# A change to a kernel

A Trainium2 kernel in raw Bass. Each change is traced through the code before it is run; then its result is given, and at the end why.

## The inputs

From the reference program:

~~~python
D_MODEL = 1024
BATCH = 1
SEQ = 128
DEPTH = 1
DEC_BATCH = 1
DEC_SEQ = 512
PAST_LEN = 256
GRID_W = 64
MIX_WIDTH = D_MODEL
LRU_WIDTH = MIX_WIDTH // 2
LRU_HEADS = 8
LRU_HEAD_DIM = LRU_WIDTH // LRU_HEADS
LRU_C = 8.0
CONV_W = 4
CONV_PAD_LEFT = 2
RET_WIDTH = MIX_WIDTH - LRU_WIDTH
RET_HEADS = 4
RET_DK = RET_WIDTH // RET_HEADS
RET_DV = RET_WIDTH // RET_HEADS
RET_CHUNK = 64
RET_DECAY_OFFSET_FWD = 5.0
RET_DECAY_OFFSET_BWD = 5.5
ROPE_BASE = 10000.0
IN_PROJ_WIDTH = 2 * LRU_WIDTH + 4 * RET_WIDTH
IN_SPLITS = (LRU_WIDTH, 2 * LRU_WIDTH, 2 * LRU_WIDTH + RET_WIDTH,
             2 * LRU_WIDTH + 2 * RET_WIDTH, 2 * LRU_WIDTH + 3 * RET_WIDTH)
N_EXPERTS = 16
EC_CAPACITY_FACTOR = 2
EXPERT_FF = 2 * D_MODEL
N_MOD = 6
EPS = 1e-6
kernel_name = 'hybrid_rglru_retention_ecmoe_diffusion_step'
~~~

The reference program's inputs, by name, type and shape:

~~~text
x_prompt: float32 [1, 128, 1024]
x_sample: float32 [1, 512, 1024]
c: float32 [1, 1024]
state_lru: float32 [1, 1, 2, 512]
state_ret: float32 [1, 1, 2, 4, 128, 128]
c_ctx: float32 [1024]
ada_w: float32 [1, 1024, 6144]
ada_b: float32 [1, 6144]
norm_mix_pre: float32 [1, 1024]
norm_mix_post: float32 [1, 1024]
norm_ffn_pre: float32 [1, 1024]
norm_ffn_post: float32 [1, 1024]
w_in: float32 [1, 1024, 3072]
conv_w: float32 [1, 4, 512]
conv_b: float32 [1, 512]
lru_wa: float32 [1, 2, 8, 64, 64]
lru_ba: float32 [1, 2, 512]
lru_wi: float32 [1, 2, 8, 64, 64]
lru_bi: float32 [1, 2, 512]
lru_lambda: float32 [1, 2, 512]
w_out: float32 [1, 1024, 1024]
router_w: float32 [1, 1024, 16]
exp_w_gate: float32 [1, 16, 1024, 2048]
exp_w_up: float32 [1, 16, 1024, 2048]
exp_w_down: float32 [1, 16, 2048, 1024]
~~~

## The kernel

This version passes the check below. Parts that the changes do not touch are left out, as marked.

~~~python
from contextlib import ExitStack
import concourse.bass as bass
from concourse import mybir
F32 = mybir.dt.float32
F32R = mybir.dt.float32r
ALU = mybir.AluOpType
ACT = mybir.ActivationFunctionType
AX = mybir.AxisListType
P = 128
D = 1024
KT = D // P
LAT, CTX = 512, 128
TOK = LAT + CTX
TILES = TOK // P
LW = 512
CT = LW // P
HEADS, DK = 4, 128
NEXP = 16
CAP_L, CAP_C = 2 * LAT // NEXP, 2 * CTX // NEXP
SLOTS = CAP_L + CAP_C
FF = 2 * D
NB = FF // 512
EPS = 1e-6
RAW, WS = 4, 3
CH = 2048
ADA_FIRST = [0, 1, 2, 3]
WIN = [1, 0, 2, 3, 4, 5]
ADA_MID = [6, 7, 8, 9]
ADA_GATES = [4, 5, 10, 11]
N_WIN = 2 * len(ADA_FIRST)
N_MID = N_WIN + 2 * len(WIN)
N_GATES = N_MID + 2 * len(ADA_MID)
N_WOUT = N_GATES + 2 * len(ADA_GATES)
N_EXP = N_WOUT + 4
PER_E = 24
N_BODY = N_EXP + 6
DVE_COLS = 1536
S_ABS, S_EXP, S_C8, S_NC8, S_SS, S_RSTD, S_WO, S_X1 = 0, 8, 24, 32, 40, 58, 48, 64
S_FIN, S_MAX, S_SUM, S_REC, S_T, S_ST, S_O = 80, 88, 93, 98, 104, 112, 120
GATES_AT = {0: 0, 2: 1, 4: 2, 5: 3}
C_ID, C_XI, C_ZETA, C_IOTA, C_SELC, C_SELB = 0, 128, 160, 168, 328, 330
C_N = 586
R_C, R_PRE, R_FPRE, R_CW, R_CB, R_BA, R_BI, R_LAM, R_H0, R_ADAB = 0, 16, 24, 32, 48, 52, 60, 68, 76, 84
R_N = 116
def build(nc, x_ctx, x_lat, c, state_lru, state_ret, c_ctx, ada_w, ada_b, norm_mix_pre, norm_mix_post,
          norm_ffn_pre, norm_ffn_post, w_in, conv_w, conv_b, lru_wa, lru_ba, lru_wi, lru_bi, lru_lambda,
          w_out, router_w, exp_gate, exp_up, exp_down, consts, decay, rope, y_ctx, y_lat, new_lru, new_ret):
    ctx = ExitStack()
    sb = lambda n, s, d=F32: ctx.enter_context(nc.sbuf_tensor(n, s, d))
    sem = lambda n: ctx.enter_context(nc.semaphore(n))
    raw = sb("raw", [P, RAW, CH])
    w_hi = sb("w_hi", [P, WS, CH], F32R)
    w_lo = sb("w_lo", [P, WS, CH], F32R)
    act_hi = sb("act_hi", [P, KT * TOK], F32R)
    act_lo = sb("act_lo", [P, KT * TOK], F32R)
    arena = sb("arena", [P, 18944])
    const = sb("const", [P, C_N])
    rows = sb("rows", [P, D])
    cond = sb("cond", [P, KT, 66], F32R)
    par = sb("par", [P, R_N])
    sil = sb("sil", [P, 16])
    modc = sb("modc", [P, 2, 32])
    aff = sb("aff", [P, 2, 2, KT])
    rw = sb("rw", [P, KT, NEXP])
    sp = sb("sp", [P, TILES, 2, NEXP])
    ecol = sb("ecol", [P, TILES, 2])
    gate = sb("gate", [P, 1])
    sm = sb("sm", [P, 128])
    psum = [ctx.enter_context(nc.psum_tensor(f"bank{i}", [P, 512], F32)) for i in range(8)]
    def region(at, *shape):
        n = 1
        for s in shape:
            n *= s
        v = arena[:, at:at + n]
        if len(shape) == 1:
            return v
        names = " ".join("abcd"[:len(shape)])
        return v.rearrange(f"p ({names}) -> p {names}", **{"abcd"[i]: shape[i] for i in range(len(shape))})
    gel = region(0, CT, TOK)
    qT = region(2560, HEADS, TOK)
    kT = region(5120, HEADS, TOK)
    v_t = region(7680, TILES, LW)
    xc = region(10240, CT, TOK)
    sg = region(10240, TILES, LW)
    x_in = region(12800, TILES, D)
# ... lines 86 to 118 left out
    ident = const[:, C_ID:C_ID + P]
    xi = const[:, C_XI:C_XI + 32].rearrange("p (t h d) -> p t h d", t=4, h=HEADS)
    zeta = const[:, C_ZETA:C_ZETA + 8].rearrange("p (h d) -> p h d", h=HEADS)
    iota = const[:, C_IOTA:C_IOTA + 2 * SLOTS].rearrange("p (g s) -> p g s", g=2)
    selc = const[:, C_SELC:C_SELC + 2]
    selb = const[:, C_SELB:C_SELB + 2 * P].rearrange("p (g m) -> p g m", g=2)
    lst = rows[:, 512:768]
    lrow = rows[0:8, 768:896]
    gw = rows[:, :].rearrange("p (k d c j) -> p k d c j", k=2, d=2, c=CT)
    const_in, par_in, x_ld, x_re, rw_in, gw_in, rope_in = map(sem, (
        "const_in", "par_in", "x_loaded", "x_reloaded", "router_in", "lru_gates_in", "rope_in"))
# ... lines 130 to 138 left out
    x_sq, xn_rd, xT_ps, h_tmp, h_hi, h_lo = map(sem, ("x_squares", "xn_ready", "xT_ps", "h_tmp", "h_hi", "h_lo"))
    win_ps, yl_ev, xl_ev, rope_t, qk_rd, qk_ctx, v_ev, g_ev = map(sem, (
        "win_ps", "yl_out", "conv_done", "rope_terms", "qk_ready", "qk_ctx_out", "v_out", "g_out"))
    gt_ps, gt_ev, lr_exp, lr_gx, lr_w, lr_sq, lr_done = map(sem, (
# ... lines 143 to 163 left out
    def block_cols(w, blk, half):
        return w[:, 4 * half:4 * half + 4, blk * 512:(blk + 1) * 512]
    def prologue_source(n):
        if n < N_WIN:
            return block_cols(aw, ADA_FIRST[n // 2], n % 2)
        if n < N_MID:
            return block_cols(wi, WIN[(n - N_WIN) // 2], n % 2)
        if n < N_GATES:
            return block_cols(aw, ADA_MID[(n - N_MID) // 2], n % 2)
        if n < N_WOUT:
            return block_cols(aw, ADA_GATES[(n - N_GATES) // 2], n % 2)
        return block_cols(wo, (n - N_WOUT) // 2, n % 2)
    def expert_source(e, kind, b, half):
        if kind == "d":
            w = exp_down[bass.ds(e, 1), b * 512:(b + 1) * 512, :].rearrange("o (p j) n -> p (o j) n", p=P)
            return w[:, 2 * half:2 * half + 2, :]
        w = {"g": exp_gate, "u": exp_up}[kind]
        w = w[bass.ds(e, 1), :, b * 512:(b + 1) * 512].rearrange("o (k p) n -> p (o k) n", p=P)
        return w[:, 4 * half:4 * half + 4, :]
    def body_chunks(last):
        order = [("u", 1, 0), ("d", 0, 0), ("g", 2, 0), ("u", 2, 0), ("d", 1, 0), ("g", 3, 0), ("u", 3, 0), ("d", 2, 0)]
        if not last:
            order += [("g", 0, 1)]
        order += [("d", 3, 0)]
        if not last:
            order += [("u", 0, 1), ("g", 1, 1)]
        return [(kind, b, half, nxt) for kind, b, nxt in order for half in range(2)]
    FIRST_CHUNKS = [(kind, b, half) for kind, b in (("g", 0), ("u", 0), ("g", 1)) for half in range(2)]
    SCATTER_BANKS = (7, 6, 4, 5, 7, 6, 4, 5, 7, 4)
    SCATTER_AT = {("u", 0, 1): range(0, 4), ("g", 1, 0): range(4, 7), ("g", 1, 1): range(7, 10)}
    def chunk_view(ring, n, cols):
        return ring[:, n % ring.shape[1], :].rearrange("p (k n) -> p k n", n=cols)
    def load(sp_e, n, e, src, cols):
        if n >= RAW or not isinstance(e, int):
            sp_e.wait_ge(lo_pool, e * PER_E + (n - RAW + 1))
            sp_e.wait_ge(lo_dve, e * PER_E + (n - RAW + 1))
        sp_e.dma_start(chunk_view(raw, n, cols), src).then_inc(raw_in[n % RAW], 16)
    def split_hi(act, n, e=0):
        act.wait_ge(raw_in[n % RAW], e * (16 * PER_E // RAW) + 16 * (n // RAW + 1))
        if n >= WS:
            act.wait_ge(w_used, e * PER_E + (n - WS + 1))
        nc.scalar.copy(w_hi[:, n % WS, :], raw[:, n % RAW, :]).then_inc(hi_done, 1)
    def split_lo(eng, who, n, e=0):
        eng.wait_ge(hi_done, e * PER_E + (n + 1))
        ops, done, at = {"dve": (nc.vector, lo_dve, slice(0, DVE_COLS)), "pool": (nc.gpsimd, lo_pool, slice(DVE_COLS, CH))}[who]
        ops.tensor_tensor(w_lo[:, n % WS, at], raw[:, n % RAW, at], w_hi[:, n % WS, at], ALU.subtract).then_inc(done, 1)
    def chunk_ready(pe, n, e=0):
        pe.wait_ge(lo_dve, e * PER_E + (n + 1))
        pe.wait_ge(lo_pool, e * PER_E + (n + 1))
    def used(eng, n, e=0):
        eng.wait_ge(w_used, e * PER_E + (n + 1))
    def ada_chunk(i):
        return (0, N_MID - 8, N_GATES - 16)[i // 4] + 2 * i
    def win_ready(eng, bi, u):
        if u == (CT if bi < 4 else TILES) - 1:
            used(eng, N_WIN + 2 * bi + 1)
        else:
            eng.wait_ge(win_ps, (0, 3, 6, 9, 12, 16)[bi] + u + 1)
    def wout_ready(eng, n2, t):
        if t == TILES - 1:
            used(eng, N_WOUT + 2 * n2 + 1)
        else:
            eng.wait_ge(wo_ps, 4 * n2 + t + 1)
    def three(out, lh, ll, rh, rl, start, stop, **kw):
        nc.tensor.matmul(out, lh, rl, start=start, stop=False, **kw)
        nc.tensor.matmul(out, ll, rh, start=False, stop=False, **kw)
        return nc.tensor.matmul(out, lh, rh, start=False, stop=stop, **kw)
    LAST = NEXP - 1
    block = ctx.enter_context(nc.Block())
    @block.sync
    def _(sync):
        for n in range(N_EXP):
            load(sync, n, 0, prologue_source(n), 512)
        for i, (kind, b, half) in enumerate(FIRST_CHUNKS):
            load(sync, N_EXP + i, 0, expert_source(0, kind, b, half), 512)
        def body(e, last):
            for i, (kind, b, half, nxt) in enumerate(body_chunks(last)):
                load(sync, N_BODY + i, e, expert_source(e + nxt, kind, b, half), D if kind == "d" else 512)
# ... lines 242 to 245 left out
        sync.wait_ge(out_lru, 16)
        sync.wait_ge(out_ret, 16 * 2 * HEADS)
        sync.wait_ge(out_y, 16 * TILES)
    @block.scalar
    def _(act):
        pr = par_rows
        act.dma_start(const[:, :], consts).then_inc(const_in, 16)
        for r0, a in ((R_C, c), (R_C + 8, c_ctx), (R_PRE, norm_mix_pre), (R_FPRE, norm_ffn_pre), (R_CW, conv_w),
                      (R_CB, conv_b), (R_BA, lru_ba), (R_BI, lru_bi), (R_LAM, lru_lambda), (R_H0, state_lru),
                      (R_ADAB, ada_b[0:16, :]), (R_ADAB + 16, ada_b[24:40, :])):
            act.dma_start(pr[r0:r0 + a.shape[0], :], a).then_inc(par_in, 16)
# ... lines 257 to 263 left out
        act.wait_ge(par_rd, 1)
        nc.scalar.activation(sil[:, :], par[:, R_C:R_C + 16], ACT.Silu).then_inc(sil_rd, 1)
        act.wait_ge(lam_abs, 1)
        nc.scalar.activation(sm[:, S_EXP:S_EXP + 8], sm[:, S_ABS:S_ABS + 8], ACT.Exp, scale=-1.0).then_inc(lam_exp, 1)
        act.wait_ge(x_ld, 16 * TILES)
        for t in range(TILES):
            if t:
                act.wait_ge(x_sq, t)
            nc.scalar.activation(junk0, x_in[:, t, :], ACT.Square, accum_out=sm[:, S_SS + t:S_SS + t + 1]).then_inc(x_sq, 1)
        roots = [0]
        def root(at, n=TILES):
            roots[0] += 1
            act.wait_ge(root_in, roots[0])
            nc.scalar.activation(sm[:, at:at + n], sm[:, at:at + n], ACT.Sqrt).then_inc(root_out, 1)
        root(S_RSTD)
        for n in range(WS, N_WIN + WS):
            split_hi(act, n)
        act.wait_ge(col_ps, 4)
        for kind, w in ((0, lru_wa), (1, lru_wi)):
            for par_h in range(2):
                for d in range(2):
                    act.dma_start(gw[64 * par_h:64 * par_h + 64, kind, d, :, :],
                                  w[d, par_h::2].rearrange("h i j -> i h j")).then_inc(gw_in, 16)
        for kt in range(KT):
            act.wait_ge(h_tmp, kt + 1)
            nc.scalar.copy(hT_hi[:, kt, :], hT_tmp[:, kt % 2, :]).then_inc(h_hi, 1)
        def yl_out(ct):
            if ct == 0:
                win_ready(act, 0, CT - 1)
                act.wait_ge(h_lo, KT)
            nc.scalar.activation(gel[:, ct, 0:LAT], psum[ct][:, :], ACT.Gelu_apprx_tanh).then_inc(yl_ev, 1)
            nc.scalar.activation(gel[:, ct, LAT:], psum[4][:, ct * P:(ct + 1) * P], ACT.Gelu_apprx_tanh).then_inc(yl_ev, 1)
        def qk_ctx_out(i, dst, bank):
            win_ready(act, 2 + i, CT - 1)
            nc.scalar.copy(dst[:, :, LAT:], psum[bank][:, :].rearrange("p (h t) -> p h t", h=HEADS)).then_inc(qk_ctx, 1)
        def lru_gates_out(s):
            ct, d, ctxp = s // 4, s // 2 % 2, s % 2
            act.wait_ge(gt_ps, s + 1)
            if s % 4 == 0:
                if ct:
                    act.wait_ge(lr_done, ct)
                else:
                    act.wait_ge(xn_rd, TILES)
                    act.wait_ge(xT_ps, KT)
            for kind, dst, r0 in ((0, lr_r, R_BA), (1, lr_g, R_BI)):
                src = psum[6][:, kind * P:(kind + 1) * P] if ctxp else psum[6 + kind][:, :]
                at = slice(LAT, TOK) if ctxp else slice(0, LAT)
                nc.scalar.activation(dst[:, d, at], src, ACT.Sigmoid,
                                     bias=par[:, r0 + 4 * d + ct:r0 + 4 * d + ct + 1]).then_inc(gt_ev, 1)
        def lru_exp(ct):
            act.wait_ge(gt_ev, 8 * (ct + 1))
            if ct == 0:
                act.wait_ge(c8_rd, 1)
            for d in range(2):
                j = 4 * d + ct
                nc.scalar.activation(lr_a[:, d, :], lr_r[:, d, :], ACT.Exp, scale=sm[:, S_C8 + j:S_C8 + j + 1]).then_inc(lr_exp, 1)
                nc.scalar.activation(lr_t[:, d, :], lr_r[:, d, :], ACT.Tanh, scale=sm[:, S_NC8 + j:S_NC8 + j + 1]).then_inc(lr_exp, 1)
        def lru_sqrt(ct):
            act.wait_ge(lr_w, ct + 1)
            nc.scalar.activation(lr_t[:, :, :], lr_t[:, :, :], ACT.Sqrt).then_inc(lr_sq, 1)
        def lru_cat(ct):
            act.wait_ge(lr_done, ct + 1)
            if ct == 0:
                used(act, N_MID - 1)
            nc.scalar.copy(hT_hi[:, ct, :], gel[:, ct, :]).then_inc(cat_hi, 1)
        def tok_out(i, t):
            win_ready(act, 4 + i, t)
            bank = psum[t] if t < 4 else psum[4 + i]
            if i == 0:
                nc.scalar.copy(v_t[:, t, :], bank[:, :]).then_inc(v_ev, 1)
            else:
                if t == 0:
                    act.wait_ge(lr_done, CT)
                nc.scalar.activation(sg[:, t, :], bank[:, :], ACT.Silu).then_inc(g_ev, 1)
        for m in range(N_WIN, N_MID):
            bi, half = (m - N_WIN) // 2, m % 2
            ct = GATES_AT.get(m - N_WIN - 4)
            if ct is not None:
                for s in range(4 * ct, 4 * ct + 4):
                    lru_gates_out(s)
            split_hi(act, m + WS)
            if half:
                if bi == 0:
                    for u in range(CT):
                        yl_out(u)
                if bi in (2, 3):
                    qk_ctx_out(bi - 2, (qT, kT)[bi - 2], 4 + bi % 2)
                if bi == 4:
                    for t in range(TILES):
                        tok_out(0, t)
            if ct is not None:
                lru_exp(ct)
                lru_sqrt(ct)
        for t in range(TILES):
            tok_out(1, t)
        for ct in range(CT):
            lru_cat(ct)
        act.wait_ge(lst_ev, 1)
        act.dma_start(new_lru, lrow).then_inc(out_lru, 16)
        def ret_loads(h):
            if h == 0:
                act.wait_ge(lr_done, CT)
                act.wait_ge(rope_t, 2 * HEADS)
                act.wait_ge(qk_rd, 2 * HEADS)
            if h >= 2:
                act.wait_ge(sc_ev, 4 * (h - 1))
                act.wait_ge(scc_ev, h - 1)
                act.wait_ge(pv_ps, h - 1)
            act.dma_start(dec[:, h % 2, :], decay[h]).then_inc(dec_in[h % 2], 16)
            act.dma_start(s0[:, h % 2, :].rearrange("p (d e) -> p d e", d=2),
                          state_ret[:, h].rearrange("d k e -> k d e")).then_inc(dec_in[h % 2], 16)
        ret_loads(0)
        ret_loads(1)
        for h in range(HEADS):
            m0 = N_MID + 2 * h
            act.wait_ge(st_ps, h + 1)
            if h >= 1:
                act.wait_ge(out_ret, 32 * h)
            nc.scalar.copy(lst[:, 0:2 * DK], psum[6][:, P:3 * P]).then_inc(st_ev, 1)
            act.wait_ge(st_ev, h + 1)
            for d in range(2):
                act.dma_start(new_ret[d, h], lst[:, d * DK:(d + 1) * DK]).then_inc(out_ret, 16)
            if h + 2 < HEADS:
                ret_loads(h + 2)
            root(S_O)
# ... lines 389 to 392 left out
            split_hi(act, m0 + 1 + WS)
        act.wait_ge(ret_o, HEADS)
        act.wait_ge(rt_ps, HEADS)
        act.wait_ge(kt_ps, HEADS)
        act.dma_start(mg1[4:5, :], ada_b[16:24, :].rearrange("(o a) b -> o (a b)", o=1)).then_inc(gbias1, 16)
        act.dma_start(post, norm_mix_post.partition_broadcast(P)).then_inc(post_in, 16)
        act.wait_ge(col_ps, 8)
        act.wait_ge(out_ret, 32 * HEADS)
        act.wait_ge(out_lru, 16)
        act.dma_start(rows[4:5, :], ada_b[40:48, :].rearrange("(o a) b -> o (a b)", o=1)).then_inc(gbias2, 16)
        for n in range(N_GATES + WS, N_WOUT + WS):
            split_hi(act, n)
        act.wait_ge(pv_ps, HEADS)
        act.wait_ge(st_ps, HEADS)
        for t in range(TILES):
            act.dma_start(xn2[:, t, :], x_lat[t * P:(t + 1) * P, :] if t < 4 else x_ctx).then_inc(x_re, 16)
# ... lines 409 to 438 left out
        def gathered_half(e, pr2, hf):
            act.wait_ge(xs_f, 2 * e + (hf + 1))
            nc.scalar.copy(xs[pr2][0][:, 4 * hf:4 * hf + 4, :], xs_tmp[:, hf, :].rearrange("p (k s) -> p k s", k=4)).then_inc(xs_h, 1)
        gathered_half(0, 0, 0)
        gathered_half(0, 0, 1)
        def silu(n, e, b):
            used(act, n, e)
            nc.scalar.activation(sgl[0:SLOTS, b % 2, :], psum[b % 2][0:SLOTS, :], ACT.Silu).then_inc(sl_ev, 1)
        def hidT_hi(e, b):
            act.wait_ge(ht_ps, 4 * e + (b + 1))
            nc.scalar.copy(hidT[b % 2][0], psum[6][:, 0:4 * SLOTS]).then_inc(ht_hi, 1)
        for i, (kind, b, half) in enumerate(FIRST_CHUNKS):
            split_hi(act, N_EXP + i + WS)
            if half and kind == "g":
                silu(N_EXP + i, 0, b)
        hidT_hi(0, 0)
        def body(e, pr2, last):
            for i, (kind, b, half, nxt) in enumerate(body_chunks(last)):
                if not last or i + WS < len(body_chunks(last)):
                    split_hi(act, N_BODY + i + WS, e)
                if half and kind == "g":
                    silu(N_BODY + i, e, b)
                    if b:
                        hidT_hi(e + nxt, b - 1)
                if kind == "u" and b == 1 and half:
                    act.wait_ge(oht_ps, e + 1)
                    nc.scalar.copy(onehotT[:, 0:LAT], psum[6][0:SLOTS, :]).then_inc(oht_ev, 1)
                    nc.scalar.copy(onehotT[:, LAT:], psum[7][0:SLOTS, 0:P]).then_inc(oht_ev, 1)
                    nc.scalar.copy(gate[0:SLOTS, :], psum[7][0:SLOTS, P:P + 1]).then_inc(oht_ev, 1)
                if not last and kind == "g" and b == 3 and half == 0:
                    gathered_half(e + 1, 1 - pr2, 0)
                if not last and kind == "d" and b == 2 and half == 0:
                    gathered_half(e + 1, 1 - pr2, 1)
                if kind == "d" and b == 2 and half:
                    hidT_hi(e, 3)
                if kind == "d" and b == 3 and half:
                    used(act, N_BODY + i, e)
                    for hf in range(2):
# ... lines 477 to 499 left out
    def _(pe):
# ... lines 501 to 504 left out
        def ada_block(i, bank):
            for half in range(2):
                n = ada_chunk(i) + half
                chunk_ready(pe, n)
                wh, wl = chunk_view(w_hi, n, 512), chunk_view(w_lo, n, 512)
                for k in range(4):
                    kk = 4 * half + k
                    mm(psum[bank][0:66, :], cond[:, kk, :], wl[:, k, :], start=(kk == 0), stop=False)
                    last = mm(psum[bank][0:66, :], cond[:, kk, :], wh[:, k, :], start=False, stop=(kk == 7))
                last.then_inc(w_used, 1)
        def columns(i, bank, at):
            pe.wait_ge(ada_row, i + 1)
            for q in range(4):
                last = mm(psum[bank][:, at + 2 * q:at + 2 * q + 2], rows[0:4, q * P:(q + 1) * P], selc[0:4, :],
                          start=True, stop=True)
            last.then_inc(col_ps, 1)
        pe.wait_ge(cond_rd, 1)
        for i in range(4):
            if i:
                pe.wait_ge(ada_row, i)
            ada_block(i, 6)
            if i:
                if i >= 2:
                    pe.wait_ge(col_rd, i - 1)
                columns(i - 1, 7, 128)
        pe.wait_ge(col_rd, 3)
        columns(3, 7, 128)
        pe.wait_ge(xn_rd, TILES)
        for kt in range(KT):
            if kt >= 2:
                pe.wait_ge(h_tmp, kt - 1)
            for t in range(4):
                tr(psum[kt % 2][:, t * P:(t + 1) * P], x_in[:, t, kt * P:(kt + 1) * P], ident)
            tr(psum[2 + kt % 2][:, 0:P], x_in[:, 4, kt * P:(kt + 1) * P], ident).then_inc(xT_ps, 1)
        def lru_gates(s):
            ct, d, ctxp = s // 4, s // 2 % 2, s % 2
            if s:
                pe.wait_ge(gt_ev, 2 * s)
            else:
                pe.wait_ge(col_rd, 4)
                pe.wait_ge(gw_in, 16 * 8)
            pe.wait_ge(xl_ev, ct + 1)
            for kind in range(2):
                for hh in (slice(0, 64), slice(64, 128)):
                    dst = psum[6][hh, kind * P:(kind + 1) * P] if ctxp else psum[6 + kind][hh, :]
                    src = xc[hh, ct, LAT:] if ctxp else xc[hh, ct, 0:LAT]
                    last = mm(dst, gw[hh, kind, d, ct, :], src, start=True, stop=True)
            last.then_inc(gt_ps, 1)
        def bank_free(bi, u):
            if bi == 0:
                pe.wait_ge(h_tmp, KT)
            elif bi == 1:
                pe.wait_ge(yl_ev, 2 * (u + 1))
            elif bi == 2:
                pe.wait_ge(xl_ev, u + 1)
                if u == 0:
                    pe.wait_ge(yl_ev, 2 * CT)
            elif bi == 3:
                pe.wait_ge(rope_t, u + 1)
                if u == 0:
                    pe.wait_ge(xl_ev, CT)
            elif bi == 4:
                pe.wait_ge(rope_t, HEADS + u + 1) if u < 4 else pe.wait_ge(qk_ctx, 1)
            else:
                pe.wait_ge(v_ev, u + 1) if u < 4 else pe.wait_ge(qk_ctx, 2)
        for n in range(N_WIN, N_MID):
            bi, half = (n - N_WIN) // 2, n % 2
            chunk_ready(pe, n)
            pe.wait_ge(h_lo, 4 * (half + 1) if bi == 0 else KT)
            wh, wl = chunk_view(w_hi, n, 512), chunk_view(w_lo, n, 512)
            units = CT if bi < 4 else TILES
            for u in range(units):
                if half == 0:
                    bank_free(bi, u)
                for k in range(4):
                    kk = 4 * half + k
                    first, final = kk == 0, kk == 7
                    if bi < 4:
                        a, b = wh[:, k, u * P:(u + 1) * P], wl[:, k, u * P:(u + 1) * P]
                        three(psum[u][:, :], a, b, hT_hi[:, kk, 0:LAT], hT_lo[:, kk, 0:LAT], first, final)
                        last = three(psum[4 + bi % 2][:, u * P:(u + 1) * P], a, b, hT_hi[:, kk, LAT:], hT_lo[:, kk, LAT:],
                                     first and u == 0, final and u == 3, skip_group_check=True)
                    else:
                        at = slice(u * P, (u + 1) * P)
                        last = three(psum[u if u < 4 else bi][:, :], hT_hi[:, kk, at], hT_lo[:, kk, at],
                                     wh[:, k, :], wl[:, k, :], first, final)
                if u == units - 1:
                    last.then_inc(w_used, 1)
                elif half:
                    last.then_inc(win_ps, 1)
                if n - N_WIN - 4 in GATES_AT and u < 4:
                    lru_gates(4 * GATES_AT[n - N_WIN - 4] + u)
        pe.wait_ge(lr_done, CT)
        pe.wait_ge(gt_ev, 32)
        tr(psum[6][0:8, 0:P], sm[:, S_ST:S_ST + 8], ident).then_inc(lst_ps, 1)
        for h in range(HEADS):
            hc = slice(h * DK, (h + 1) * DK)
            if h == 0:
                pe.wait_ge(qk_rd, 2 * HEADS)
                pe.wait_ge(qk_ctx, 2)
                pe.wait_ge(v_ev, TILES)
# ... lines 606 to 610 left out
            for j in range(4):
                if j >= 2:
                    pe.wait_ge(sc_ev, 4 * h + j - 1)
                mm(psum[j % 2][:, :], kT[:, h, j * P:(j + 1) * P], qT[:, h, 0:LAT], start=True, stop=True).then_inc(sc_ps, 1)
                if j == 1:
                    pe.wait_ge(dec_in[h % 2], 32 * (h // 2 + 1))
                    for t in range(4):
                        mm(psum[3 + t // 2][:, (t % 2) * 2 * DK:(t % 2 + 1) * 2 * DK], qT[:, h, t * P:(t + 1) * P],
                           s0[:, h % 2, :], start=True, stop=True)
            mm(psum[5][:, 0:P], kT[:, h, LAT:], qT[:, h, LAT:], start=True, stop=True).then_inc(scc_ps, 1)
            if h:
                pe.wait_ge(st_ev, h)
                pe.wait_ge(rt_lo, 2 * h)
            tr(psum[6][:, 3 * P:], kT[:, h, LAT:], ident).then_inc(kt_ps, 1)
            pe.wait_ge(scc_ev, h + 1)
            mm(psum[5][:, P:2 * P], sc_c, v_t[:, 4, hc], start=True, stop=True)
# ... lines 627 to 644 left out
        gate_banks = (2, 3, 5, 6)
        def gate_rows(src):
            for g in range(2):
                for half in range(2):
                    mm(psum[gate_banks[2 * g + half]][:, :], selb[0:5, g, :], src[0:5, half * 512:(half + 1) * 512],
                       start=True, stop=True).then_inc(gr_ps, 1)
        for i in range(8, 12):
            pe.wait_ge(ada_row, i if i < 10 else i - 1)
            ada_block(i, i % 2)
        pe.wait_ge(rt_lo, 2 * HEADS)
        pe.wait_ge(st_ev, HEADS)
        pe.wait_ge(ada_row, 12)
        pe.wait_ge(gbias1, 16)
        gate_rows(mg1)
        pe.wait_ge(cat_lo, CT)
        for n in range(N_WOUT, N_EXP):
            n2, half = (n - N_WOUT) // 2, n % 2
            chunk_ready(pe, n)
            wh, wl = chunk_view(w_hi, n, 512), chunk_view(w_lo, n, 512)
            for t in range(TILES):
                if half == 0 and n2 == 0 and t == 2:
                    pe.wait_ge(gr_ev, 4)
                if half == 0 and n2:
# ... lines 668 to 677 left out
        def logits(t):
            pe.wait_ge(h2_act, 4 * (t + 1))
            pe.wait_ge(h2_dve, t + 1)
            for k in range(KT):
                last = mm(psum[4][:, t * NEXP:(t + 1) * NEXP], h2T[:, t % 2, k, :], rw[:, k, :], start=(k == 0), stop=(k == 7))
            last.then_inc(lg_ps, 1)
# ... lines 684 to 705 left out
        def gather(hf):
            for k in range(4):
                for t in range(TILES):
                    last = mm(psum[7][:, k * SLOTS:(k + 1) * SLOTS], xn2[:, t, (4 * hf + k) * P:(4 * hf + k + 1) * P],
                              oneh[:, t, :], start=(t == 0), stop=(t == 4))
            last.then_inc(ga_ps, 1)
# ... lines 712 to 738 left out
        def hid_T(e, b):
            pe.wait_ge(hid_rd, 4 * e + (b + 1))
            hb = hid[0:SLOTS, b % 2, :].rearrange("s (p j) -> s j p", j=4)
            for j in range(4):
                last = tr(psum[6][:, j * SLOTS:(j + 1) * SLOTS], hb[:, j, :], ident[0:SLOTS, 0:SLOTS])
            last.then_inc(ht_ps, 1)
# ... lines 745 to 749 left out
        for i, (kind, b, half) in enumerate(FIRST_CHUNKS):
            up_or_gate(N_EXP + i, 0, b + (2 if kind == "u" else 0), half, xs[0])
        hid_T(0, 0)
        def scatter(e, i):
            if i == 0:
                pe.wait_ge(ye_l, 2 * e + 2)
            if i >= 4:
                pe.wait_ge(fs_add, 10 * e + 2 + (i - 4 if i < 9 else 6))
            at = slice((i % 2) * 512, (i % 2 + 1) * 512)
            t = i // 2
            mm(psum[SCATTER_BANKS[i]][:, :], onehotT[:, t * P:(t + 1) * P], ye[1][:, at], start=True, stop=False)
            mm(psum[SCATTER_BANKS[i]][:, :], onehotT[:, t * P:(t + 1) * P], ye[0][:, at], start=False, stop=True).then_inc(fs_ps, 1)
        def body(e, pr2, last):
            for i, (kind, b, half, nxt) in enumerate(body_chunks(last)):
# ... lines 764 to 801 left out
                if half and kind == "d" and b == 2:
                    pe.wait_ge(ht_lo, 4 * e + 3)
                    hid_T(e, 3)
                if nxt and (kind, b, half) in SCATTER_AT:
                    if b == 0:
                        pe.wait_ge(xs_f, 2 * e + 4)
# ... lines 808 to 821 left out
    def _(dve):
        tt, ts, stt, cp = nc.vector.tensor_tensor, nc.vector.tensor_scalar, nc.vector.scalar_tensor_tensor, nc.vector.tensor_copy
        steps = [0]
        def step(ins):
            steps[0] += 1
            ins.then_inc(dve_step, 1)
            dve.wait_ge(dve_step, steps[0])
        def bc(a, *shape):
            return a.unsqueeze(len(a.shape)).to_broadcast(list(a.shape) + list(shape))
        dve.wait_ge(par_ps, 1)
        cp(par[:, :], psum[7][:, 0:R_N]).then_inc(par_rd, 1)
        dve.wait_ge(par_rd, 1)
        lam = par[:, R_LAM:R_LAM + 8]
        stt(sm[:, S_ABS:S_ABS + 8], lam, -1.0, lam, ALU.mult, ALU.max).then_inc(lam_abs, 1)
        dve.wait_ge(sil_rd, 1)
        dve.wait_ge(cond_0, 1)
        sil2 = sil[:, :].rearrange("p (g k) -> p k g", g=2)
        parts = cond[:, :, 0:4].rearrange("p k (g a) -> p k g a", a=2)
        step(cp(parts[:, :, :, 0], sil2))
        tt(parts[:, :, :, 1], sil2, parts[:, :, :, 0], ALU.subtract).then_inc(cond_rd, 1)
        for n in range(WS):
            split_lo(dve, "dve", n)
        dve.wait_ge(lam_exp, 1)
        u, s, s2, q = (sm[:, a:a + 8] for a in (S_EXP, 16, S_T, S_T + 8))
        step(ts(s, u, 2.0, None, ALU.add))
        step(nc.vector.reciprocal(s, s))
        step(tt(s, s, u, ALU.mult))
        step(tt(s2, s, s, ALU.mult))
        step(ts(q, s2, 1.0 / 17, None, ALU.mult))
        for k in (15, 13, 11, 9, 7, 5, 3):
            step(stt(q, q, 1.0 / k, s2, ALU.add, ALU.mult))
        step(stt(q, q, 1.0, s, ALU.add, ALU.mult))
        step(ts(s2, lam, -1.0, 0.0, ALU.mult, ALU.max))
        step(stt(s, q, 2.0, s2, ALU.mult, ALU.add))
        ts(sm[:, S_C8:S_C8 + 8], s, -8.0, None, ALU.mult)
        ts(sm[:, S_NC8:S_NC8 + 8], s, 8.0, None, ALU.mult).then_inc(c8_rd, 1)
        def rstd(dst, src, n):
            rstd_start(dst, src, n)
            roots[1] += 1
            dve.wait_ge(root_out, roots[1])
        roots = [0, 0]
        def rstd_start(dst, src, n):
            step(ts(dst, src, 1.0 / n, EPS, ALU.mult, ALU.add))
            nc.vector.reciprocal(dst, dst).then_inc(root_in, 1)
            roots[0] += 1
        dve.wait_ge(x_sq, TILES)
        rstd(sm[:, S_RSTD:S_RSTD + TILES], sm[:, S_SS:S_SS + TILES], D)
        for t in range(TILES):
            ts(x_in[:, t, :], x_in[:, t, :], sm[:, S_RSTD + t:S_RSTD + t + 1], None, ALU.mult).then_inc(xn_rd, 1)
        def row_copy(i, bank, dst):
            used(dve, ada_chunk(i) + 1)
            if 1 <= i < 9:
                dve.wait_ge(col_ps, i)
            cp(dst[0:4, :], psum[bank][0:4, :]).then_inc(ada_row, 1)
        def col_out(i, bank, at):
            dve.wait_ge(col_ps, i + 1)
            tt(modc[:, :, 4 * i:4 * i + 4], psum[bank][:, at:at + 8].rearrange("p (q g) -> p g q", g=2),
               par[:, R_ADAB + 4 * i:R_ADAB + 4 * i + 4].unsqueeze(1).to_broadcast([P, 2, 4]), ALU.add).then_inc(col_rd, 1)
        for m in range(N_WIN):
            split_lo(dve, "dve", m + WS)
            if m % 2:
                row_copy(m // 2, 6, rows[:, 0:512])
            elif m >= 4:
                col_out(m // 2 - 2, 7, 128)
        col_out(2, 7, 128)
        col_out(3, 7, 128)
        dve.wait_ge(col_rd, 4)
        for g in range(2):
            step(stt(aff[:, 0, g, :], modc[:, g, 8:16], 1.0, par[:, R_PRE:R_PRE + 8], ALU.add, ALU.mult))
        def h_low(kt):
            dve.wait_ge(h_hi, kt + 1)
            tt(hT_lo[:, kt, :], hT_tmp[:, kt % 2, :], hT_hi[:, kt, :], ALU.subtract).then_inc(h_lo, 1)
        for kt in range(KT):
            dve.wait_ge(xT_ps, kt + 1)
            if kt >= 2:
                dve.wait_ge(h_lo, kt - 1)
            ts(hT_tmp[:, kt % 2, 0:LAT], psum[kt % 2][:, :], aff[:, 0, 0, kt:kt + 1], modc[:, 0, kt:kt + 1], ALU.mult, ALU.add)
            ts(hT_tmp[:, kt % 2, LAT:], psum[2 + kt % 2][:, 0:P], aff[:, 0, 1, kt:kt + 1],
               modc[:, 1, kt:kt + 1], ALU.mult, ALU.add).then_inc(h_tmp, 1)
            if kt:
                h_low(kt - 1)
        h_low(KT - 1)
        def conv(ct):
            win_ready(dve, 1, ct)
            if ct == 0:
                win_ready(dve, 1, CT - 1)
            w = [par[:, R_CW + 4 * tap + ct:R_CW + 4 * tap + ct + 1] for tap in range(4)]
            parts = ((psum[ct][:, :], xc[:, ct, 0:LAT]), (psum[5][:, ct * P:(ct + 1) * P], xc[:, ct, LAT:]))
            for src, dst in parts:
                last = ts(dst, src, w[2], par[:, R_CB + ct:R_CB + ct + 1], ALU.mult, ALU.add)
            step(last)
            for tap, lo, hi in ((0, 2, 0), (1, 1, 0), (3, 0, 1)):
                for src, dst in parts:
                    n = dst.shape[1]
                    a, b = slice(lo, n - hi), slice(hi, n - lo)
                    last = stt(dst[:, a], src[:, b], w[tap], dst[:, a], ALU.mult, ALU.add)
                if tap < 3:
                    step(last)
            last.then_inc(xl_ev, 1)
        def rope_terms(i, dst, h):
            n = 4 * i + h
            win_ready(dve, 2 + i, h)
            if n == 0:
                dve.wait_ge(rope_in, 32)
            if n >= 2:
                dve.wait_ge(qk_rd, n - 1)
            tt(dst[:, h, 0:LAT], psum[h][:, :], rope_c, ALU.mult)
            tt(rope_tmp[0:64, n % 2, :], psum[h][64:128, :], rope_s[64:128, :], ALU.mult)
            tt(rope_tmp[64:128, n % 2, :], psum[h][0:64, :], rope_s[0:64, :], ALU.mult).then_inc(rope_t, 1)
        def lru(ct):
            dve.wait_ge(lr_exp, 4 * (ct + 1))
            step(tt(lr_r, lr_a, lr_a, ALU.mult))
            stt(lr_t, lr_r, 1.0, lr_t, ALU.add, ALU.mult).then_inc(lr_w, 1)
            dve.wait_ge(lr_sq, ct + 1)
            dve.wait_ge(lr_gx, ct + 1)
            step(tt(lr_t, lr_t, lr_g, ALU.mult))
            for d, h0 in ((0, par[:, R_H0 + ct:R_H0 + ct + 1]), (1, par[:, R_H0 + 4 + ct:R_H0 + 5 + ct])):
                for lo, n, init in ((0, LAT, h0), (LAT, CTX, 0.0)):
                    o, a, b = (x[:, d, lo:lo + n] for x in (lr_r, lr_a, lr_t))
                    if d:
                        o, a, b = o[:, ::-1], a[:, ::-1], b[:, ::-1]
                    last = nc.vector.tensor_tensor_scan(o, a, b, init, ALU.mult, ALU.add)
            step(last)
            cp(sm[:, S_ST + ct:S_ST + ct + 1], lr_r[:, 0, TOK - 1:TOK])
            step(cp(sm[:, S_ST + 4 + ct:S_ST + 5 + ct], lr_r[:, 1, LAT:LAT + 1]))
            step(tt(lr_r[:, 0, :], lr_r[:, 0, :], lr_r[:, 1, :], ALU.add))
            dve.wait_ge(yl_ev, 2 * (ct + 1))
            tt(gel[:, ct, :], gel[:, ct, :], lr_r[:, 0, :], ALU.mult).then_inc(lr_done, 1)
        for m in range(N_WIN, N_MID):
            bi, half = (m - N_WIN) // 2, m % 2
            split_lo(dve, "dve", m + WS)
            if half and bi in (1, 2, 3):
                for ct in range(CT):
                    conv(ct) if bi == 1 else rope_terms(bi - 2, (qT, kT)[bi - 2], ct)
            if m - N_WIN - 4 in GATES_AT:
                lru(GATES_AT[m - N_WIN - 4])
        dve.wait_ge(lst_ps, 1)
        cp(lrow, psum[6][0:8, 0:P]).then_inc(lst_ev, 1)
        for ct in range(CT):
            dve.wait_ge(cat_hi, ct + 1)
            tt(hT_lo[:, ct, :], gel[:, ct, :], hT_hi[:, ct, :], ALU.subtract).then_inc(cat_lo, 1)
        for h in range(HEADS):
            hc = slice(h * DK, (h + 1) * DK)
            m0 = N_MID + 2 * h
            dve.wait_ge(dec_in[h % 2], 32 * (h // 2 + 1))
            for j in range(4):
                dve.wait_ge(sc_ps, 4 * h + j + 1)
                tt(sc[:, j, :], psum[j % 2][:, :], dec[:, h % 2, 384 - P * j:896 - P * j], ALU.mult).then_inc(sc_ev, 1)
            dve.wait_ge(scc_ps, h + 1)
            tt(sc_c, psum[5][:, 0:P], dec[:, h % 2, 384:512], ALU.mult).then_inc(scc_ev, 1)
            dve.wait_ge(kt_ps, h + 1)
            ts(kz[:, 0, :], psum[6][:, 3 * P:], zeta[:, h, 0:1], None, ALU.mult)
            ts(kz[:, 1, :], psum[6][:, 3 * P:], zeta[:, h, 1:2], None, ALU.mult).then_inc(kz_ev, 1)
            dve.wait_ge(pv_ps, h + 1)
            cp(o_t[:, 4, :], psum[5][:, P:2 * P])
            for d in range(2):
                for t in range(4):
                    cross = psum[3 + t // 2][:, (t % 2) * 2 * DK + d * DK:(t % 2) * 2 * DK + (d + 1) * DK]
                    if d == 0:
                        last = ts(o_t[:, t, :], cross, xi[:, t, h, 0:1], None, ALU.mult)
                    else:
                        last = stt(o_t[:, t, :], cross, xi[:, t, h, 1:2], o_t[:, t, :], ALU.mult, ALU.add)
                step(last)
            step(tt(o_t[:, 0:4, :], o_t[:, 0:4, :], psum[2][:, :].rearrange("p (t e) -> p t e", t=4), ALU.add))
            if h:
                dve.wait_ge(rt_ps, h)
            step(tt(ro_t, o_t, o_t, ALU.mult))
            step(nc.vector.tensor_reduce(sm[:, S_O:S_O + TILES], ro_t, AX.X, ALU.add))
            rstd(sm[:, S_O:S_O + TILES], sm[:, S_O:S_O + TILES], DK)
            step(tt(ro_t, o_t, bc(sm[:, S_O:S_O + TILES], DK), ALU.mult))
# ... lines 992 to 1001 left out
        for i in range(8, 12):
            if i == 10:
                dve.wait_ge(out_ret, 32 * HEADS)
                dve.wait_ge(out_lru, 16)
            row_copy(i, i % 2, (mg1 if i < 10 else rows[:, :])[:, (i % 2) * 512:(i % 2 + 1) * 512])
            for n in (N_GATES + 2 * (i - 8) + WS, N_GATES + 2 * (i - 8) + 1 + WS):
                split_lo(dve, "dve", n)
        def gate_row(first, banks=(2, 3, 5, 6)):
            dve.wait_ge(post_in, 16 * (first // 4 + 1))
            for g in range(2):
                for half in range(2):
                    at = slice(half * 512, (half + 1) * 512)
                    dve.wait_ge(gr_ps, first + 2 * g + half + 1)
                    tt(g_row[:, g, at], psum[banks[2 * g + half]][:, :], post[:, at], ALU.mult).then_inc(gr_ev, 1)
        gate_row(0)
        dve.wait_ge(col_rd, 8)
        for g in range(2):
            step(stt(aff[:, 1, g, :], modc[:, g, 24:32], 1.0, par[:, R_FPRE:R_FPRE + 8], ALU.add, ALU.mult))
        for n2 in range(2):
            for t in range(TILES):
# ... lines 1022 to 1028 left out
        dve.wait_ge(wo_ev, 2 * TILES)
        step(tt(sm[:, S_T:S_T + TILES], both[:, :, 0], both[:, :, 1], ALU.add))
        rstd(sm[:, S_T:S_T + TILES], sm[:, S_T:S_T + TILES], D)
        dve.wait_ge(x_re, 16 * TILES)
        def norm2_start(t):
            dve.wait_ge(x1_sq, t + 1)
            rstd_start(sm[:, S_O + t:S_O + t + 1], sm[:, S_X1 + t:S_X1 + t + 1], D)
        def normed2(t):
            roots[1] += 1
            dve.wait_ge(root_out, roots[1])
            ts(xn2[:, t, :], x1[:, t, :], sm[:, S_O + t:S_O + t + 1], None, ALU.mult).then_inc(xn2_rd, 1)
        for t in range(TILES):
            step(stt(x1[:, t, :], x1[:, t, :], sm[:, S_T + t:S_T + t + 1], g_row[:, t // 4, :], ALU.mult, ALU.mult))
            tt(x1[:, t, :], x1[:, t, :], xn2[:, t, :], ALU.add).then_inc(x1_rd, 1)
            if t >= 1:
                norm2_start(t - 1)
# ... lines 1045 to 1049 left out
        for t in range(TILES):
# ... lines 1051 to 1054 left out
            step(tt(dst, psum[2 * (t % 2) + 1][:, :].rearrange("p (k t) -> p k t", k=4), bc(aff[:, 1, g, 4:8], P), ALU.mult))
            tt(dst, dst, bc(modc[:, g, 20:24], P), ALU.add).then_inc(h2_dve, 1)
        lg = psum[4][:, 0:TILES * NEXP].rearrange("p (t e) -> p t e", t=TILES)
        ex = sm[:, 0:TILES * NEXP].rearrange("p (t e) -> p t e", t=TILES)
# ... lines 1059 to 1082 left out
        def onehot(e1, e):
            cp(ecol[:, :, :], sp[:, :, :, bass.ds(e1, 1)].rearrange("p t a o -> p t (a o)")).then_inc(ec_rd, 1)
            dve.wait_ge(ec_rd, e + 1) if not isinstance(e, int) or e else dve.wait_ge(ec_rd, 1)
            for t in range(TILES):
                last = ts(oneh[:, t, :], iota[:, t // 4, :], ecol[:, t, 1:2], None, ALU.is_equal)
            last.then_inc(oh_rd, 1)
        def gathered(e, hf):
            dve.wait_ge(ga_ps, 2 * e + (hf + 1))
            ps = psum[7][:, 0:4 * SLOTS].rearrange("p (k s) -> p k s", k=4)
            dst = xs_tmp[:, hf, :].rearrange("p (k s) -> p k s", k=4)
            k4 = slice(4 * hf, 4 * hf + 4)
            for g, at, n in ((0, slice(0, CAP_L), CAP_L), (1, slice(CAP_L, SLOTS), CAP_C)):
                last = tt(dst[:, :, at], ps[:, :, at], bc(aff[:, 1, g, k4], n), ALU.mult)
            last.then_inc(xs_m, 1)
            dve.wait_ge(xs_m, 2 * e + (hf + 1))
            for g, at, n in ((0, slice(0, CAP_L), CAP_L), (1, slice(CAP_L, SLOTS), CAP_C)):
                last = tt(dst[:, :, at], dst[:, :, at], bc(modc[:, g, 16 + 4 * hf:20 + 4 * hf], n), ALU.add)
            last.then_inc(xs_f, 1)
        def gathered_lo(e, pr2, hf):
            dve.wait_ge(xs_h, 2 * e + (hf + 1))
            k4 = slice(4 * hf, 4 * hf + 4)
            tt(xs[pr2][1][:, k4, :], xs_tmp[:, hf, :].rearrange("p (k s) -> p k s", k=4), xs[pr2][0][:, k4, :],
               ALU.subtract).then_inc(xs_l, 1)
        def hidden(n, e, own, b):
            used(dve, n, e)
            dve.wait_ge(sl_ev, 4 * own + (b + 1))
            tt(hid[0:SLOTS, b % 2, :], psum[2 + b % 2][0:SLOTS, :], sgl[0:SLOTS, b % 2, :], ALU.mult).then_inc(hid_rd, 1)
        def hidT_lo(e, b):
            dve.wait_ge(ht_hi, 4 * e + (b + 1))
            tt(hidT[b % 2][1], psum[6][:, 0:4 * SLOTS], hidT[b % 2][0], ALU.subtract).then_inc(ht_lo, 1)
# ... lines 1113 to 1117 left out
        for i, (kind, b, half) in enumerate(FIRST_CHUNKS):
# ... lines 1119 to 1164 left out
        def scattered(e, i):
            dst = facc[:, i // 2, (i % 2) * 512:(i % 2 + 1) * 512]
            dve.wait_ge(fs_ps, 10 * e + (i + 1))
            tt(dst, dst, psum[SCATTER_BANKS[i]][:, :], ALU.add).then_inc(fs_add, 1)
        with dve.Fori(0, LAST - 1, 2) as e:
            body(e, 0, False)
# ... lines 1171 to 1177 left out
        for t in range(TILES):
            step(stt(facc[:, t, :], facc[:, t, :], sm[:, S_O + t:S_O + t + 1], g_row[:, t // 4, :], ALU.mult, ALU.mult))
            tt(facc[:, t, :], facc[:, t, :], x1[:, t, :], ALU.add).then_inc(fin_y, 1)
    @block.gpsimd
    def _(pool):
# ... lines 1183 to 1187 left out
        for m in range(N_WIN, N_MID):
            bi, half = (m - N_WIN) // 2, m % 2
            split_lo(pool, "pool", m + WS)
            if half and bi in (2, 3):
                for h in range(HEADS):
                    pool.wait_ge(rope_t, 4 * (bi - 2) + h + 1)
                    dst = (qT, kT)[bi - 2][:, h, 0:LAT]
                    nc.gpsimd.tensor_tensor(dst, dst, rope_tmp[:, h % 2, :], ALU.add).then_inc(qk_rd, 1)
            if m - N_WIN - 4 in GATES_AT:
                ct = GATES_AT[m - N_WIN - 4]
                pool.wait_ge(gt_ev, 8 * (ct + 1))
                nc.gpsimd.tensor_tensor(lr_g, lr_g, xc[:, ct, :].unsqueeze(1).to_broadcast([P, 2, TOK]), ALU.mult).then_inc(lr_gx, 1)
        for n in range(N_MID + WS, N_EXP + WS):
            split_lo(pool, "pool", n)
# ... lines 1202 to 1205 left out
        def body(e, last):
            for i in range(len(body_chunks(last)) - (WS if last else 0)):
                split_lo(pool, "pool", N_BODY + i + WS, e)
# ... lines 1209 to 1244 left out
def kernel(x_prompt, x_sample, c, state_lru, state_ret, c_ctx, ada_w, ada_b, norm_mix_pre, norm_mix_post,
# ... lines 1246 to 1263 left out
    for name, a in ins.items():
        arrays[f"in_{name}"] = np.ascontiguousarray(a)
        args[name] = nc.dram_tensor(f"in_{name}", a.shape, F32, kind="ExternalInput").ap()
    for name, shape in outs.items():
        args[name] = nc.dram_tensor(f"out_{name}", shape, F32, kind="ExternalOutput").ap()
# ... lines 1269 to 1273 left out
~~~

## The check

Each version is built for the chip and then run in the instruction-level simulator with its race detector on. The run must end, and the outputs must be finite and agree with the reference within bounds. A version can fail by a data race, a semaphore race, a deadlock, NaN or inf, wrong values, a read of memory that it has not written, or a refusal by the build. The simulator fills memory that was never written with NaN and refuses most reads of bytes that still belong to an earlier tile.

## Change 1, to the kernel above

~~~diff
--- before.py
+++ after.py
@@ -37,7 +37,7 @@
 DVE_COLS = 1536
 S_ABS, S_EXP, S_C8, S_NC8, S_SS, S_RSTD, S_WO, S_X1 = 0, 8, 24, 32, 40, 58, 48, 64
 S_FIN, S_MAX, S_SUM, S_REC, S_T, S_ST, S_O = 80, 88, 93, 98, 104, 112, 120
-GATES_AT = {0: 0, 2: 1, 4: 2, 5: 3}
+GATES_AT = {0: 0, 2: 1, 4: 2, 6: 3}
 C_ID, C_XI, C_ZETA, C_IOTA, C_SELC, C_SELB = 0, 128, 160, 168, 328, 330
 C_N = 586
 R_C, R_PRE, R_FPRE, R_CW, R_CB, R_BA, R_BI, R_LAM, R_H0, R_ADAB = 0, 16, 24, 32, 48, 52, 60, 68, 76, 84
@@ -288,10 +288,11 @@
             act.wait_ge(h_tmp, kt + 1)
             nc.scalar.copy(hT_hi[:, kt, :], hT_tmp[:, kt % 2, :]).then_inc(h_hi, 1)
         def yl_out(ct):
+            win_ready(act, 0, ct)
             if ct == 0:
-                win_ready(act, 0, CT - 1)
                 act.wait_ge(h_lo, KT)
             nc.scalar.activation(gel[:, ct, 0:LAT], psum[ct][:, :], ACT.Gelu_apprx_tanh).then_inc(yl_ev, 1)
+        def yl_ctx_out(ct):
             nc.scalar.activation(gel[:, ct, LAT:], psum[4][:, ct * P:(ct + 1) * P], ACT.Gelu_apprx_tanh).then_inc(yl_ev, 1)
         def qk_ctx_out(i, dst, bank):
             win_ready(act, 2 + i, CT - 1)
@@ -330,6 +331,8 @@
             win_ready(act, 4 + i, t)
             bank = psum[t] if t < 4 else psum[4 + i]
             if i == 0:
+                if t == 0:
+                    act.wait_ge(qk_rd, 2 * HEADS)
                 nc.scalar.copy(v_t[:, t, :], bank[:, :]).then_inc(v_ev, 1)
             else:
                 if t == 0:
@@ -341,21 +344,24 @@
             if ct is not None:
                 for s in range(4 * ct, 4 * ct + 4):
                     lru_gates_out(s)
+            if half and bi == 0:
+                for u in range(CT - 1):
+                    yl_out(u)
+            if half and bi >= 4:
+                for t in range(TILES - 1):
+                    tok_out(bi - 4, t)
             split_hi(act, m + WS)
-            if half:
-                if bi == 0:
-                    for u in range(CT):
-                        yl_out(u)
-                if bi in (2, 3):
-                    qk_ctx_out(bi - 2, (qT, kT)[bi - 2], 4 + bi % 2)
-                if bi == 4:
-                    for t in range(TILES):
-                        tok_out(0, t)
+            if half and bi == 0:
+                yl_out(CT - 1)
+                for u in range(CT):
+                    yl_ctx_out(u)
+            if half and bi in (2, 3):
+                qk_ctx_out(bi - 2, (qT, kT)[bi - 2], 4 + bi % 2)
+            if half and bi >= 4:
+                tok_out(bi - 4, TILES - 1)
             if ct is not None:
                 lru_exp(ct)
                 lru_sqrt(ct)
-        for t in range(TILES):
-            tok_out(1, t)
         for ct in range(CT):
             lru_cat(ct)
         act.wait_ge(lst_ev, 1)
@@ -543,7 +549,7 @@
             else:
                 pe.wait_ge(col_rd, 4)
                 pe.wait_ge(gw_in, 16 * 8)
-            pe.wait_ge(xl_ev, ct + 1)
+            pe.wait_ge(xl_ev, CT + 1 if ctxp else ct + 1)
             for kind in range(2):
                 for hh in (slice(0, 64), slice(64, 128)):
                     dst = psum[6][hh, kind * P:(kind + 1) * P] if ctxp else psum[6 + kind][hh, :]
@@ -554,7 +560,7 @@
             if bi == 0:
                 pe.wait_ge(h_tmp, KT)
             elif bi == 1:
-                pe.wait_ge(yl_ev, 2 * (u + 1))
+                pe.wait_ge(yl_ev, u + 1)
             elif bi == 2:
                 pe.wait_ge(xl_ev, u + 1)
                 if u == 0:
@@ -562,7 +568,7 @@
             elif bi == 3:
                 pe.wait_ge(rope_t, u + 1)
                 if u == 0:
-                    pe.wait_ge(xl_ev, CT)
+                    pe.wait_ge(xl_ev, CT + 1)
             elif bi == 4:
                 pe.wait_ge(rope_t, HEADS + u + 1) if u < 4 else pe.wait_ge(qk_ctx, 1)
             else:
@@ -901,23 +907,24 @@
             if kt:
                 h_low(kt - 1)
         h_low(KT - 1)
-        def conv(ct):
-            win_ready(dve, 1, ct)
-            if ct == 0:
-                win_ready(dve, 1, CT - 1)
-            w = [par[:, R_CW + 4 * tap + ct:R_CW + 4 * tap + ct + 1] for tap in range(4)]
-            parts = ((psum[ct][:, :], xc[:, ct, 0:LAT]), (psum[5][:, ct * P:(ct + 1) * P], xc[:, ct, LAT:]))
-            for src, dst in parts:
-                last = ts(dst, src, w[2], par[:, R_CB + ct:R_CB + ct + 1], ALU.mult, ALU.add)
+        def conv(parts):
+            w = [[par[:, R_CW + 4 * tap + ct:R_CW + 4 * tap + ct + 1] for tap in range(4)] for ct in range(CT)]
+            for ct, src, dst in parts:
+                last = ts(dst, src, w[ct][2], par[:, R_CB + ct:R_CB + ct + 1], ALU.mult, ALU.add)
             step(last)
             for tap, lo, hi in ((0, 2, 0), (1, 1, 0), (3, 0, 1)):
-                for src, dst in parts:
+                for ct, src, dst in parts:
                     n = dst.shape[1]
                     a, b = slice(lo, n - hi), slice(hi, n - lo)
-                    last = stt(dst[:, a], src[:, b], w[tap], dst[:, a], ALU.mult, ALU.add)
+                    last = stt(dst[:, a], src[:, b], w[ct][tap], dst[:, a], ALU.mult, ALU.add)
                 if tap < 3:
                     step(last)
             last.then_inc(xl_ev, 1)
+        def conv_lat(ct):
+            win_ready(dve, 1, ct)
+            conv([(ct, psum[ct][:, :], xc[:, ct, 0:LAT])])
+        def conv_ctx():
+            conv([(ct, psum[5][:, ct * P:(ct + 1) * P], xc[:, ct, LAT:]) for ct in range(CT)])
         def rope_terms(i, dst, h):
             n = 4 * i + h
             win_ready(dve, 2 + i, h)
@@ -928,10 +935,11 @@
             tt(dst[:, h, 0:LAT], psum[h][:, :], rope_c, ALU.mult)
             tt(rope_tmp[0:64, n % 2, :], psum[h][64:128, :], rope_s[64:128, :], ALU.mult)
             tt(rope_tmp[64:128, n % 2, :], psum[h][0:64, :], rope_s[0:64, :], ALU.mult).then_inc(rope_t, 1)
-        def lru(ct):
+        def lru_weight(ct):
             dve.wait_ge(lr_exp, 4 * (ct + 1))
             step(tt(lr_r, lr_a, lr_a, ALU.mult))
             stt(lr_t, lr_r, 1.0, lr_t, ALU.add, ALU.mult).then_inc(lr_w, 1)
+        def lru_scan(ct):
             dve.wait_ge(lr_sq, ct + 1)
             dve.wait_ge(lr_gx, ct + 1)
             step(tt(lr_t, lr_t, lr_g, ALU.mult))
@@ -942,19 +950,28 @@
                         o, a, b = o[:, ::-1], a[:, ::-1], b[:, ::-1]
                     last = nc.vector.tensor_tensor_scan(o, a, b, init, ALU.mult, ALU.add)
             step(last)
+        def lru_out(ct):
             cp(sm[:, S_ST + ct:S_ST + ct + 1], lr_r[:, 0, TOK - 1:TOK])
             step(cp(sm[:, S_ST + 4 + ct:S_ST + 5 + ct], lr_r[:, 1, LAT:LAT + 1]))
             step(tt(lr_r[:, 0, :], lr_r[:, 0, :], lr_r[:, 1, :], ALU.add))
-            dve.wait_ge(yl_ev, 2 * (ct + 1))
+            dve.wait_ge(yl_ev, 2 * CT)
             tt(gel[:, ct, :], gel[:, ct, :], lr_r[:, 0, :], ALU.mult).then_inc(lr_done, 1)
         for m in range(N_WIN, N_MID):
             bi, half = (m - N_WIN) // 2, m % 2
+            parts = (lru_weight, lru_scan, lru_out) if half and bi >= 2 else ()
+            for u in range(CT - 1):
+                if half and bi == 1:
+                    conv_lat(u)
+                if half and bi in (2, 3):
+                    rope_terms(bi - 2, (qT, kT)[bi - 2], u)
+                if parts:
+                    parts[u](bi - 2)
             split_lo(dve, "dve", m + WS)
-            if half and bi in (1, 2, 3):
-                for ct in range(CT):
-                    conv(ct) if bi == 1 else rope_terms(bi - 2, (qT, kT)[bi - 2], ct)
-            if m - N_WIN - 4 in GATES_AT:
-                lru(GATES_AT[m - N_WIN - 4])
+            if half and bi == 1:
+                conv_lat(CT - 1)
+                conv_ctx()
+            if half and bi in (2, 3):
+                rope_terms(bi - 2, (qT, kT)[bi - 2], CT - 1)
         dve.wait_ge(lst_ps, 1)
         cp(lrow, psum[6][0:8, 0:P]).then_inc(lst_ev, 1)
         for ct in range(CT):
~~~

### Trace

1. Hunks in order.
- `GATES_AT`: group 3 moves from key 5 (m=17) to key 6 (m=18). Semaphores gt_ps, gt_ev, lr_*; banks 6 and 7.
- `yl_out`: waits per unit and evacuates banks 0–3 only. `yl_ctx_out` takes bank 4 afterwards. yl_ev now counts four latent, then four context.
- `tok_out`: new wait `qk_rd` 8 before the first write to `v_t`.
- ACT loop: the first units are evacuated before `split_hi`, the last after it; the g tiles move inside the loop.
- PE: `xl_ev` 5 for context gates, `yl_ev` u+1 for bi 1, `xl_ev` 5 for bi 3.
- DVE: `conv` is split into `conv_lat` (four incs) and `conv_ctx` (one inc); `lru` into weight, scan, out; the loop is interleaved and runs before `split_lo`.

2. `GATES_AT`. N_WIN=8, N_MID=20, so the keys give m=12, 14, 16, 18, which is half 0 of bi 2, 3, 4, 5. PE, ACT and Pool all index the table at the same m. DVE uses `bi - 2` at half 1: m=13, 15, 17, 19 give ct 0, 1, 2, 3. The four engines agree on the group. Chunk 18 writes banks 0–3 and 5, so banks 6 and 7 are free for its gates.

3. yl. PE increments win_ps in chunk 9 after u=0, 1, 2, each after the final matmul of banks u and 4. Does ACT read a bank being written? `yl_out(0)` waits win_ps 1 and reads bank 0 while PE writes bank 1 and bank 4. `yl_out(3)` waits `used` of chunk 9 (w_used 10), and the bank 4 reads follow it. The Trainium skill makes a collision a matter of bank and quadrant; no bank is shared here. Chunk 10 writes bank u after yl_ev u+1, meaning `yl_out(u)` finished, and uses bank 5 for context. Bank 4 returns in chunk 12, where u=0 waits `yl_ev, 2 * CT` = 8. `lru_out` also waits 8 before touching `gel`. Closed.

4. conv. At m=11 `conv_lat(0..2)` wait win_ps 4, 5, 6 and read banks 0..2 while PE fills later banks and bank 5. `split_lo(14)` needs `split_hi(14)`, which needs w_used 12, the end of chunk 11; PE meets no gate or bank wait there. Then `conv_lat(3)` waits w_used 12, and `conv_ctx` reads bank 5 behind it. Each tap round ends in `step`, so the read-modify-write of `xc` sees completed writes; in `conv_ctx` the step rides on the fourth instruction, and the DVE queue is strict FIFO by the Trainium skill. xl_ev becomes 1..4, then 5. Chunk 12 writes bank u after xl_ev u+1; chunk 14 writes bank 5 after xl_ev 5.

5. Gate reads of `xc`. s=0 (ct 0, latent) waits xl_ev 1; s=1 (context) waits 5, so all context columns exist. s=12 waits 4, s=13 waits 5. Pool reads the whole of `xc[:, ct, :]` only after gt_ev 8*(ct+1), which follows the context gates. Closed by `CT + 1 if ctxp else ct + 1`.

6. Could the interleave deadlock? m=12: ACT evacuates gates 0..3, runs `split_hi(15)` and `lru_exp(0)`, then stops in `lru_sqrt(0)` for lr_w 1. DVE at m=12 needs only hi_done 16, already given. At m=13 DVE does `rope_terms(0,0)` (win_ps 7, chunk 13) and `lru_weight(0)`, releasing ACT. `lru_scan(0)` needs lr_sq 1 and lr_gx 1, the latter from Pool at m=12. `rope_terms` n=2 needs qk_rd 1: Pool's m=13 first does `split_lo(16)`, needing ACT's `split_hi(16)` and w_used 14. ACT is past lru_sqrt, and chunk 13 has its splits from m=10. So it moves. `lru_out(0)` gives lr_done 1.

7. Middle trip, m=14 and 15. Chunk 14 writes bank 3 after rope_t 4, given after DVE's `split_lo(16)`. Gates 4..7 are evacuated at ACT m=14 after lr_done 1. DVE m=15: n=4 needs qk_rd 3, n=5 needs 4, both from Pool's m=13 adds; n=6 needs 5, behind Pool `split_lo(18)` and ACT `split_hi(18)`, which follow `lru_sqrt(1)`, released by `lru_weight(1)` at u=0. No cycle.

8. Last trips. m=17: ACT waits qk_rd 8 and win_ps 13 to 16, copies v tiles, then `split_hi(20)`. DVE runs group 2 and gives lr_done 3. m=18: gates 12..15 need lr_done 3; `split_hi(21)` follows w_used 19; `lru_sqrt(3)` waits for DVE m=19, whose only obstacle, `split_lo(21)`, is already fed. m=19: `tok_out(1,0)` waits lr_done 4; DVE gives it through `lru_out(3)` before `split_lo(22)`, so ACT's later `split_hi(22)` does not hold it. Pool's lr_gx 4 comes at m=18. Good.

9. Overlays lose ordering when work moves. Formerly ACT at m=17 waited lr_done 3, which through lr_gx 3 followed Pool's rope adds at m=15. Now it has seen only lr_done 2, tied to Pool m=14, which precedes the k adds. Were `rope_tmp` in `v_t`'s region, that write would race; its placement is left out. The new `act.wait_ge(qk_rd, 2 * HEADS)` covers that placement, and the rope tables' reads too, since qk_rd 8 implies rope_t 8 as well. `sg` shares columns 10240 onward with `xc`; its first write waits lr_done 4, after every gate and Pool read. `gel`'s first write keeps `h_lo` KT.

10. The lr buffers. `lru_gates_out` for ct≥1 waits lr_done ct, which follows scan, out and the `gel` multiply. `lru_weight` overwrites `lr_r` after lr_exp 4(ct+1), so both ACT readers are done. The scan's overwrite of `lr_r` lies behind lr_sq, hence lr_w. `lru_out` reads after `step(last)`, though one rope call may intervene. Closed.

11. v and g banks. win_ready bases 12 and 16 match 3·4 and 12+4. `tok_out(0,t)` reads bank t while PE is at t+1; tile 4 in bank 4 waits w_used 18. Chunk 18 writes bank u after v_ev u+1; bank 5 after qk_ctx 2. g tile 4 reads bank 5 after w_used 20. PE's waits at lines 606–610 before the retention banks are left out, but g_ev still totals 5.

12. Names and operands: `parts` in the DVE loop rebinds a name no closure uses; `parts[u]` has three entries for u 0..2. Shapes in `conv` remain two-dimensional, with n=512 or 128. The instructions keep the former engines and memories.

13. Weighing: no fault is found. The riskiest new access is the early write of `v_t`, closed by the `qk_rd` 8 wait; next is the context conv, closed by `xl_ev` 5. What remains is a left-out user of xl_ev or yl_ev. The forecast is a pass.

Verdict before the run: it passes the check (chance of passing: 88 in 100).

### Result

The version passed the check.

## Why change 1 passed

A near version failed with a data race:

~~~text
RaceCondition: Single-core race (core 0)
WRITE(arena) without proper synchronization with prior op READ(arena) which is Pool instruction #34, but this WRITE is only synchronized with Pool instructions through #33.
Prior Instruction I-7246 :  PL TensorTensor wait:S[rope_terms]>=7 out=[dt.float32@arena_set+6400:[[18944, 128], [1, 512]]] in=[dt.float32@arena_set+6400:[[18944, 128], [1, 512]], dt.float32@arena_set+7680:[[18944, 128], [1, 512]]] op=AluOpType.add  update:S[qk_ready]++1
Current Instruction I-643 : ACT TensorCopy wait:S[win_ps]>=13 out=[dt.float32@arena_set+7680:[[18944, 128], [1, 512]]] in=[dt.float32@bank0_set:[[512, 128], [1, 512]]]  update:S[v_out]++1
~~~

From that version to this one:

~~~diff
--- before.py
+++ after.py
@@ -332,4 +332,6 @@
             bank = psum[t] if t < 4 else psum[4 + i]
             if i == 0:
+                if t == 0:
+                    act.wait_ge(qk_rd, 2 * HEADS)
                 nc.scalar.copy(v_t[:, t, :], bank[:, :]).then_inc(v_ev, 1)
             else:
~~~

The easiest break is the first write of `v_t`. The version now evacuates v tiles before `split_hi`, at the start of m=17, with group 3's gates moved to m=18. In the passing kernel those gates ran first at m=17, and `act.wait_ge(lr_done, ct)` with ct=3 ordered ACT behind Pool: `lr_done` 3 needs `lr_gx` 3, issued by Pool after the k adds of m=15.

The near version lacks `act.wait_ge(qk_rd, 2 * HEADS)`. Its message names the pair: Pool's add at arena+6400, which is `kT` head 2 (5120 + 2·640), reads 7680; ACT's copy with `win_ps` 13 writes 7680, the start of `v_t`. So `rope_tmp` overlays `v_t`.

"Through #33" fits the code. `win_ps` 13 follows chunk 16, whose unit 3 waits `rope_t` 8; DVE's n=7 call waits `qk_rd` 6, which is k head 1. Heads 2 and 3 stay unordered. `qk_rd` 8 covers both, since each Pool add increments it on completion.

The rule comes from the message and code: a write over bytes that another engine has read needs proper synchronization with that engine's last reader, here by a wait. On a chip the near version's reuse would be unordered too (not run).

The trace in hindsight. Step 9 decided it: it found the ordering lost when the gates moved, and the `qk_rd` 8 wait that restores it. It treated the placement of `rope_tmp` as left out; the message puts a slot at arena+7680.

False in step 9: "Now it has seen only lr_done 2". `win_ps` 13 also carries `rope_t` 8 and hence `qk_rd` 6, so two k adds were exposed. False in step 8: "whose only obstacle, `split_lo(21)`"; `lru_weight(3)` also waits `lr_exp` 16, which ACT gives before `lru_sqrt(3)`. False in step 4: "Each tap round ends in `step`"; `if tap < 3` leaves out the last round, which ends in `last.then_inc(xl_ev, 1)`, and the readers of `xc` are ordered by `xl_ev`. Too broad in step 1: only the first three units run before `split_lo`; the last unit and `conv_ctx` follow it.

The pass settles, for the simulator, the deadlock walks and step 11's doubt over the left-out PE waits.

To carry over. When an evacuation is moved ahead of another wait, list the readers on other engines that the old wait covered in the destination's bytes, and check that a remaining wait reaches the last of them.
